# A change to a kernel

A Trainium2 kernel in raw Bass. Each change is traced through the code before it is run; then its result is given, and at the end why.

## The inputs

From the reference program:

~~~python
D_MODEL = 1024
BATCH = 1
SEQ = 256
DEPTH = 1
N_MIXERS = 2
RMS_EPS = 1e-5
SSD_EXPAND = 2
SSD_D_INNER = SSD_EXPAND * D_MODEL
SSD_HEADDIM = 64
SSD_N_HEADS = SSD_D_INNER // SSD_HEADDIM
SSD_N_GROUPS = 4
SSD_HEADS_PER_GROUP = SSD_N_HEADS // SSD_N_GROUPS
SSD_D_STATE = 128
SSD_D_CONV = 4
SSD_CHUNK = 128
SSD_GN = SSD_N_GROUPS * SSD_D_STATE
SSD_CONV_DIM = SSD_D_INNER + 2 * SSD_GN
SSD_IN_DIM = SSD_D_INNER + SSD_CONV_DIM + SSD_N_HEADS
DA_HEAD_DIM = 64
DA_N_HEADS = D_MODEL // (2 * DA_HEAD_DIM)
DA_Q_BLOCK = 128
MEM_LEN = 256
XA_N_HEADS = 4
XA_HEAD_DIM = D_MODEL // XA_N_HEADS
N_EXPERTS = 32
TOP_K = 4
D_FF = D_MODEL
SWIGLU_LIMIT = 7.0
SWIGLU_ALPHA = 1.702
MOE_BLOCK = 256
N_SSD_LAYERS = (DEPTH + N_MIXERS - 1) // N_MIXERS
N_DA_LAYERS = DEPTH // N_MIXERS
kernel_name = 'hybrid_ssd_diffattn_memxattn_moe'
~~~

The reference program's inputs, by name, type and shape:

~~~text
x: float32 [1, 256, 1024]
mem: float32 [1, 256, 1024]
mixer_norm: float32 [1, 1024]
xattn_norm: float32 [1, 1024]
mem_norm: float32 [1, 1024]
ffn_norm: float32 [1, 1024]
ssd_w_in: float32 [1, 1024, 5152]
ssd_conv_w: float32 [1, 4, 3072]
ssd_conv_b: float32 [1, 3072]
ssd_dt_bias: float32 [1, 32]
ssd_a_log: float32 [1, 32]
ssd_d: float32 [1, 32]
ssd_norm: float32 [1, 2048]
ssd_w_out: float32 [1, 2048, 1024]
da_w_qkv: float32 [0, 1024, 3072]
da_lambda_q1: float32 [0, 64]
da_lambda_k1: float32 [0, 64]
da_lambda_q2: float32 [0, 64]
da_lambda_k2: float32 [0, 64]
da_subln: float32 [0, 128]
da_w_o: float32 [0, 1024, 1024]
xa_w_q: float32 [1, 1024, 1024]
xa_w_kv: float32 [1, 1024, 2048]
xa_w_o: float32 [1, 1024, 1024]
moe_w_router: float32 [1, 1024, 32]
moe_b_router: float32 [1, 32]
moe_w_gate_up: float32 [1, 32, 1024, 2048]
moe_b_gate_up: float32 [1, 32, 2048]
moe_w_down: float32 [1, 32, 1024, 1024]
moe_b_down: float32 [1, 32, 1024]
final_norm: float32 [1024]
~~~

## The kernel

This version passes the check below. Parts that the changes do not touch are left out, as marked.

~~~python
from contextlib import ExitStack
import concourse.bass as bass
from concourse import mybir
F32 = mybir.dt.float32
F32R = mybir.dt.float32r
I32 = mybir.dt.int32
U32 = mybir.dt.uint32
ALU = mybir.AluOpType
ACT = mybir.ActivationFunctionType
AX_X = mybir.AxisListType.X
ds = bass.ds
P = 128
SEQ = 256
TC = SEQ // P
D = 1024
KD = D // P
DI = 2048
HEADS, HD, GROUPS, HPG = 32, 64, 4, 8
GW_ = DI // GROUPS
NCONV = 3072 // P
XH, XHD = 4, 256
NE, TOPK = 32, 4
SLOTS = 64
CHUNKS = SEQ // SLOTS
NCOL = NE * CHUNKS
DUMMY = NCOL
PAIRS = NE // 2
MAX_EXTRA = TOPK * SEQ // (SLOTS + 1)
EXTRA_PAIRS = (MAX_EXTRA + 1) // 2
EPS = 1e-5
LIMIT, ALPHA = 7.0, 1.702
WP = 4096
EP = 2048
EPIECES = 12
RSLOTS = 8
HSLOTS = 4
def build(nc, x, mem, mixer_norm, xattn_norm, mem_norm, ffn_norm, w_in, conv_w, conv_b, dt_bias, a_log,
          d_skip, ssd_norm, w_out, xa_w_q, xa_w_kv, xa_w_o, w_router, b_router, w_gate_up, b_gate_up,
          w_down, b_down, final_norm, out):
    with ExitStack() as ctx:
        def sb(name, shape, dt=F32):
            return ctx.enter_context(nc.sbuf_tensor(name, shape, dt))
        def sem(name):
            return ctx.enter_context(nc.semaphore(name))
        def big(name, floats):
            start = -(-nc.sbuf_base // 32) * 32
            return sb(name, [P, floats]), start
        ring, ring_at = big("ring", (RSLOTS + HSLOTS) * EP)
        wring, wring_at = big("wring", 3 * WP)
        mid, mid_at = big("mid", HSLOTS * EP)
        h = sb("h", [P, TC, D])
        sq, sq_at = big("sq", 2048)
        def part(base, first, end, r=None, **sizes):
            v = base[:, first:end]
            return v.rearrange(r, **sizes) if r else v
        lo_ring = nc.alloc_sbuf_tensor_at("lo_ring", [P, HSLOTS * EP], F32R, offset=ring_at + 4 * RSLOTS * EP)
        hi_ring = nc.alloc_sbuf_tensor_at("hi_ring", [P, HSLOTS * EP], F32R, offset=mid_at)
        wlo = nc.alloc_sbuf_tensor_at("wlo", [P, 3 * WP], F32R, offset=wring_at)
        act_lo = nc.alloc_sbuf_tensor_at("act_lo", [P, 6144], F32R, offset=ring_at)
        uth = nc.alloc_sbuf_tensor_at("uth", [P, 4096], F32R, offset=ring_at + 4 * 12288)
        sq_lo = nc.alloc_sbuf_tensor_at("sq_lo", [P, 2048], F32R, offset=sq_at)
        xT = part(mid, 0, 2048, r="p (k s) -> p k s", k=KD)
        memT = part(mid, 2048, 4096, r="p (k s) -> p k s", k=KD)
        kT = part(mid, 4096, 6144, r="p (k s) -> p k s", k=KD)
        vb = part(mid, 6144, 8192, r="p (t n) -> p t n", t=TC)
        zs = part(ring, 0, 4096, r="p (t n) -> p t n", t=TC)
        yb = part(ring, 4096, 8192, r="p (t n) -> p t n", t=TC)
        xd = part(ring, 8192, 12288, r="p (t n) -> p t n", t=TC)
        uTh = part(uth, 0, 4096, r="p (k s) -> p k s", k=16)
        uTl = part(act_lo, 0, 4096, r="p (k s) -> p k s", k=16)
        x3 = "p (k s) -> p k s"
        xz = part(hi_ring, 4096, 6144, r=x3, k=KD), part(sq_lo, 0, 2048, r=x3, k=KD)
        xq = part(hi_ring, 0, 2048, r=x3, k=KD), part(act_lo, 4096, 6144, r=x3, k=KD)
        xo = part(hi_ring, 0, 2048, r=x3, k=KD), part(hi_ring, 2048, 4096, r=x3, k=KD)
        uT = part(ring, 12288, 16384, r="p (k s) -> p k s", k=16)
        bcT = part(ring, 16384, 18432, r="p (k s) -> p k s", k=8)
        cv = part(ring, 18432, 20480, r="p (b m s) -> p b m s", b=4, m=2)
        btok = part(ring, 18432, 18944, r="p (g n) -> p g n", g=GROUPS)
        xde = part(ring, 18944, 19456)
        ytmp = part(ring, 19456, 19968)
        cbm = part(ring, 19968, 20224, r="p (b l) -> p b l", b=2)
        mt = part(ring, 20480, 22528, r="p (b h l) -> p b h l", b=2, h=HPG)
        du = part(ring, 22528, 24576, r="p (b h l) -> p b h l", b=2, h=HPG)
        rows_a = part(ring, 20480, 20608)
        rows_b = part(ring, 20608, 20736)
        bg_rows = part(sq, 0, 512, r="p (n f) -> p n f", n=4)
        xn0 = part(ring, 4096, 6144, r="p (t n) -> p t n", t=TC)
        states = part(sq, 0, 2048, r="p (g n) -> p g n", g=GROUPS)
        xn2 = part(sq, 0, 2048, r="p (t n) -> p t n", t=TC)
        qT = part(sq, 0, 2048, r="p (k s) -> p k s", k=KD)
        g_ffn = part(sq, 0, D)
        mask4 = part(sq, D, D + 2 * NCOL, r="p (t c) -> p t c", t=TC)
        pr = part(ring, 6144, 8192, r="p (t h m) -> p t h m", t=TC, h=XH)
        prT = part(mid, 4096, 6144, r="p (h c s) -> p h c s", h=XH, c=2)
        wslot = [part(wring, WP * s, WP * (s + 1)) for s in range(3)]
        at = [3072]
        def late(n, r=None, **kw):
            v = wring[:, at[0]:at[0] + n]
            at[0] += n
            return v.rearrange(r, **kw) if r else v
        g_fin = late(D)
        xn = late(2048, "p (t n) -> p t n", t=TC)
# ... lines 103 to 151 left out
        ps = [ctx.enter_context(nc.psum_tensor(f"ps{b}", [P, 512], F32)) for b in range(8)]
        (ld_x, ld_mem, ld_rows, ld_small, ld_bg, ld_g, ld_bdn, ld_wdt, ld_wrt, cst_step, cst_done) = (
            sem(n) for n in ("ld_x", "ld_mem", "ld_rows", "ld_small", "ld_bg", "ld_g", "ld_bdn", "ld_wdt",
                             "ld_wrt", "cst_step", "cst_done"))
        w_ready = [sem(f"w_ready{s}") for s in range(3)]
        e_ready = [sem(f"e_ready{s}") for s in range(RSLOTS)]
        (e_used, par_ps, par_sb, std, normed, nt_ps, nt_dve, nt_act, dt_ps, dt_e, dt_s, da_ok, ac_ps,
         u_ps, conv_done, silu_done, z_ps, z_done, xs_ps, xs_done, bt_ps, bt_sb, dec_in, dec_ok) = (
            sem(n) for n in ("e_used", "par_ps", "par_sb", "std", "normed", "nt_ps", "nt_dve",
                             "nt_act", "dt_ps", "dt_e", "dt_s", "da_ok", "ac_ps", "u_ps", "conv_done",
                             "silu_done", "z_ps", "z_done", "xs_ps", "xs_done", "bt_ps", "bt_sb", "dec_in",
                             "dec_ok"))
        (du_ok, prep_ps, diff_ok, cb_ok, exp_ok, mt_ok, main_ps, st_ok, xde_ok, y_read, u_ok, ssu_ok, kv_ps,
         kv_sb, stdu, un_ok, ut_ps, ut_hi, ut_lo, wo_ps, h_ok) = (
            sem(n) for n in ("du_ok", "prep_ps", "diff_ok", "cb_ok", "exp_ok", "mt_ok", "main_ps", "st_ok",
                             "xde_ok", "y_read", "u_ok", "ssu_ok", "kv_ps", "kv_sb", "stdu", "un_ok", "ut_ps",
                             "ut_hi", "ut_lo", "wo_ps", "h_ok"))
        (q_ps, q_sb, sc_ps, nmax, pexp, pn_ok, pT_ps, pT_sb, pv_ps, pv_sb) = (
            sem(n) for n in ("q_ps", "q_sb", "sc_ps", "nmax", "pexp", "pn_ok", "pT_ps", "pT_sb", "pv_ps",
                             "pv_sb"))
        (rt_ps, lmax, rexp, mask_ok, gate_ok, rank_ps, cnt_ps, val_ok, pos_ps, pick_ok, lst_ps, lst_ok) = (
            sem(n) for n in ("rt_ps", "lmax", "rexp", "mask_ok", "gate_ok", "rank_ps", "cnt_ps", "val_ok",
                             "pos_ps", "pick_ok", "lst_ps", "lst_ok"))
        stack_ok, fadd, ld_gf, wh_ok, wl_ok, xz_hi, xz_lo, oh_ok = (
            sem(n) for n in ("stack_ok", "fadd", "ld_gf", "wh_ok", "wl_ok", "xz_hi", "xz_lo", "oh_ok"))
        (hi_ok, lo_ok, hot_ok, gathered, xh_ok, xs_ok, gv_ok, t_ps, gu_free, gb_ok, sg_ok, av_ok, sc_ok, st_ps,
         sT_ok, y_ok, fin_ps, fsum, stdf, o_ok, ld_out) = (
            sem(n) for n in ("hi_ok", "lo_ok", "hot_ok", "gathered", "xh_ok", "xs_ok", "gv_ok", "t_ps",
                             "gu_free", "gb_ok", "sg_ok", "av_ok", "sc_ok", "st_ps", "sT_ok", "y_ok", "fin_ps", "fsum", "stdf", "o_ok", "ld_out"))
        def cols(w, row0, c0):
            return w[row0:row0 + D, c0:c0 + 512].rearrange("(k p) n -> p k n", p=P)
        pieces = [cols(w_in, 0, DI + DI), cols(w_in, 0, DI + DI + 512)]
        pieces += [cols(w_in, 0, DI + 512 * n) for n in range(4)]
        pieces += [cols(w_in, 0, 512 * n) for n in range(4)]
        pieces += [cols(xa_w_kv, 0, 512 * n) for n in range(3)]
        pieces += [cols(w_out, D * k, 512 * n) for k in range(2) for n in range(2)]
        pieces += [cols(xa_w_kv, 0, 512 * 3)]
        pieces += [cols(xa_w_q, 0, 512 * n) for n in range(2)]
        pieces += [cols(xa_w_o, 0, 512 * n) for n in range(2)]
        W_U, W_Z, W_OUT, W_Q, W_O = 0, 6, 13, 18, 20
        KV_PIECE = (10, 11, 12, 17)
        KV_BANK = (0, 1, 0, 1, 0, 1, 0, 7)
        KV_FILL = (2, 1, 1, 1, 1, 1, 1, 1)
        def used(n):
            if n < W_Z:
                return u_ps, 2 * (n - W_U) + 2
            if n < KV_PIECE[0]:
                return z_ps, 2 * (n - W_Z) + 2
            if n in KV_PIECE:
                return kv_ps, 2 * KV_PIECE.index(n) + 2
            if n < W_Q:
                return wo_ps, (1, 2, 5, 6)[n - W_OUT]
            return (q_ps, 2 * (n - W_Q) + 2) if n < W_O else (wo_ps, 9 + n - W_O)
        SPLIT = (6, 7, 8, 9, 13, 14, 15, 16, 18, 19, 20, 21)
        even, odd = ((lo_ring, 2), (lo_ring, 3)), ((lo_ring, 1), (hi_ring, 0))
        late_ = ((lo_ring, 0), (lo_ring, 1)), ((lo_ring, 2), (lo_ring, 3))
        HI_AT = (even, odd, even, odd) + 4 * late_
        HI_FREE = ((), (), ((z_ps, 1), (z_ps, 2)), ((z_ps, 3), (z_ps, 4)), (), (),
                   ((wo_ps, 1),) * 2, ((wo_ps, 2),) * 2, ((wo_ps, 5),) * 2, ((wo_ps, 6),) * 2,
                   ((q_ps, 2),) * 2, ((q_ps, 4),) * 2)
        def w_parts(n, k):
            base, slot = HI_AT[SPLIT.index(n)][k // 4]
            c0 = EP * slot + 512 * (k % 4)
            return base[:, c0:c0 + 512], wlo[:, WP * (n % 3) + 512 * k:WP * (n % 3) + 512 * (k + 1)]
        def w_half(n, half):
            base, slot = HI_AT[SPLIT.index(n)][half]
            c0 = WP * (n % 3) + EP * half
            return wring[:, c0:c0 + EP], base[:, EP * slot:EP * (slot + 1)], wlo[:, c0:c0 + EP]
        def wpiece(n):
            return wslot[n % 3].rearrange("p (k n) -> p k n", k=KD)
        gu_dram = w_gate_up.rearrange("e (k p) (a g n) -> e g a p k n", p=P, a=2, g=2)
        dn_dram = w_down.rearrange("e (k p) n -> e p k n", p=P)
        def view(base, slot, s):
            return base[:, EP * slot:EP * (slot + 1)].rearrange("p (k n) -> p k n", k=4 if s < 8 else 2)
        def raw(n):
            return view(ring, n % RSLOTS, n % EPIECES)
        def split(s):
            return view(hi_ring, s % HSLOTS, s), view(lo_ring, s % HSLOTS, s)
        def load_expert_piece(sp, e, n):
            s = n % EPIECES
            if s < 8:
                k = 4 * (s // 2 % 2)
                src = gu_dram[e, s // 4, s % 2, :, k:k + 4, :]
            else:
                k = 2 * (s - 8)
                src = dn_dram[e, :, k:k + 2, :]
            sp.dma_start(raw(n), src).then_inc(e_ready[n % RSLOTS], 16)
        block = ctx.enter_context(nc.Block())
        @block.sync
        def _(sp):
# ... lines 242 to 267 left out
            sp.wait_ge(wo_ps, 10)
            sp.dma_start(g_fin, final_norm.partition_broadcast(P)).then_inc(ld_gf, 16)
            sp.dma_start(ysb[0:NE, :], b_down).then_inc(ld_bdn, 16)
            with sp.Fori(0, PAIRS - 1, 1) as i:
# ... lines 272 to 291 left out
        def _(pool):
            step = [0]
            def settle(ins):
                ins.then_inc(cst_step, 1)
                step[0] += 1
                pool.wait_ge(cst_step, step[0])
# ... lines 298 to 316 left out
            pool.wait_ge(da_ok, 1)
            pool.wait_ge(z_ps, 8)
            for i in range(2 * GROUPS):
                g, c = i // 2, i % 2
# ... lines 321 to 326 left out
        def _(pe):
            mm, tr = nc.tensor.matmul, nc.tensor.transpose
            def take(n):
                pe.wait_ge(w_ready[n % 3], 16 * (n // 3 + 1))
                return wpiece(n)
# ... lines 332 to 334 left out
            tr(ps[7][:, 128:168], rows_b[0:40, :], ident[0:40, 0:40]).then_inc(par_ps, 1)
            def norm_transposes(n, src, bank0=0, filler=None):
                for t in range(TC):
                    pe.wait_ge(normed, 2 * n + t + 1)
                    for b in range(4):
                        for k in (2 * b, 2 * b + 1):
                            at_ = (k % 2) * SEQ + t * P
                            last = tr(ps[bank0 + b][:, at_:at_ + P], src[:, t, k * P:(k + 1) * P], ident)
                        if t == TC - 1:
                            last.then_inc(nt_ps, 1)
                    if t == 0 and filler:
                        filler(t)
            def await_nt(n):
                pe.wait_ge(nt_dve, 4 * n + 4)
                pe.wait_ge(nt_act, 4 * n + 4)
            norm_transposes(0, xn0)
            await_nt(0)
            def dt_and_biases():
                pe.wait_ge(ld_wdt, 16)
                for t in range(TC):
                    for k in range(KD):
                        last = mm(ps[6][:, HEADS * t:HEADS * (t + 1)], xT[:, k, P * t:P * (t + 1)],
                                  wdt[:, k, :], start=k == 0, stop=k == KD - 1)
                last.then_inc(dt_ps, 1)
                pe.wait_ge(ld_bg, 16)
                for n in range(4):
                    last = tr(ps[5][:, n * P:(n + 1) * P], bg_rows[:, n, :], ident)
                last.then_inc(par_ps, 1)
            def project_T(n, banks, src, done, guard):
                w = take(n)
                for b in range(2):
                    guard(b)
                    for m in range(2):
                        for k in range(KD):
                            c0 = (2 * b + m) * P
                            last = mm(ps[banks[b]][:, SEQ * m:SEQ * (m + 1)], w[:, k, c0:c0 + P], src[:, k, :],
                                      start=k == 0, stop=k == KD - 1)
                    last.then_inc(done, 1)
            def split_tokens(n, t, bank, x_hl, k0=0, ks=range(KD), start=True, stop=True):
                xh, xl = x_hl
                for k in ks:
                    if k % 4 == 0:
                        pe.wait_ge(wl_ok, 2 * SPLIT.index(n) + k // 4 + 1)
                    wh, wl = w_parts(n, k)
                    tok = slice(P * t, P * (t + 1))
                    mm(ps[bank][:, :], xh[:, k0 + k, tok], wh, start=start and k == 0, stop=False)
                    mm(ps[bank][:, :], xh[:, k0 + k, tok], wl, start=False, stop=False)
                    last = mm(ps[bank][:, :], xl[:, k0 + k, tok], wh, start=False, stop=stop and k == KD - 1)
                return last
            for p in range(6):
                project_T(W_U + p, (2 * (p % 2), 2 * (p % 2) + 1), xT, u_ps,
                          lambda b: pe.wait_ge(conv_done, 2 * (p - 2) + b + 1) if p >= 2 else None)
                if p == 0:
                    dt_and_biases()
            def x_tokens(q):
                pe.wait_ge(silu_done, 2 * q + 6)
                for t in range(TC):
                    if q >= 1:
                        pe.wait_ge(xs_done, 2 * (q - 1) + t + 1)
                    for m in range(4):
                        last = tr(ps[4 + t][:, P * m:P * (m + 1)], uT[:, 4 * q + m, P * t:P * (t + 1)], ident)
                    last.then_inc(xs_ps, 1)
            for q in range(4):
                for half in range(2):
                    for t in range(TC):
                        if half == 0:
                            if q >= 2:
                                pe.wait_ge(z_done, 2 * (q - 2) + t + 1)
                            else:
                                pe.wait_ge(conv_done, 9 + 2 * q + t)
                        last = split_tokens(W_Z + q, t, 2 * (q % 2) + t, xz, ks=range(4 * half, 4 * half + 4))
                        if half == 1:
                            last.then_inc(z_ps, 1)
                if q == 0:
                    pe.wait_ge(par_sb, 2)
                    pe.wait_ge(dt_e, 1)
                    norm_transposes(1, vb, 4)
                else:
                    if q == 1:
                        await_nt(1)
# ... lines 415 to 485 left out
            for j in range(8):
# ... lines 487 to 491 left out
                for k in (2 * j, 2 * j + 1):
                    for t in range(TC):
                        at_ = (k % 2) * SEQ + t * P
                        last = tr(ps[(j + 2) % 4][:, at_:at_ + P], yb[:, t, k * P:(k + 1) * P], ident)
                last.then_inc(ut_ps, 1)
            pe.wait_ge(y_read, 8)
            for kh in range(2):
                pe.wait_ge(ut_lo, 4 * kh + 4)
                for n, t in ((0, 0), (0, 1), (1, 0), (1, 1)) if kh == 0 else ((0, 0), (1, 0), (0, 1), (1, 1)):
                    last = split_tokens(W_OUT + 2 * kh + n, t, 4 + 2 * n + t, (uTh, uTl), k0=KD * kh,
                                        start=kh == 0, stop=kh == 1)
                    if t == 1 or kh == 1:
                        last.then_inc(wo_ps, 1)
            keys_values(12)
            keys_values(13)
            pe.wait_ge(kv_sb, 7)
            norm_transposes(2, xn2)
            await_nt(2)
            for a in range(2):
                for b in range(2):
                    for m in range(2):
                        for k in range(KD):
                            if k % 4 == 0:
                                pe.wait_ge(wl_ok, 2 * SPLIT.index(W_Q + a) + k // 4 + 1)
                            wh, wl = w_parts(W_Q + a, k)
                            c0, dst = (2 * b + m) * P, ps[4 + 2 * a + b][:, SEQ * m:SEQ * (m + 1)]
                            mm(dst, wh[:, c0:c0 + P], xq[0][:, k, :], start=k == 0, stop=False)
                            mm(dst, wh[:, c0:c0 + P], xq[1][:, k, :], start=False, stop=False)
                            last = mm(dst, wl[:, c0:c0 + P], xq[0][:, k, :], start=False, stop=k == KD - 1)
                    last.then_inc(q_ps, 1)
            for hd in range(XH):
                pe.wait_ge(q_sb, hd + 1)
                for t in range(TC):
                    for kk in (2 * hd, 2 * hd + 1):
                        last = mm(ps[hd][:, SEQ * t:SEQ * (t + 1)], qT[:, kk, P * t:P * (t + 1)], kT[:, kk, :],
                                  start=kk == 2 * hd, stop=kk == 2 * hd + 1)
                last.then_inc(sc_ps, 1)
            keys_values(14)
            keys_values(15)
            for hd in range(XH):
                if hd == XH - 1:
                    pe.wait_ge(kv_sb, 8)
                pe.wait_ge(pn_ok, 2 * hd + 2)
                for mc in range(2):
                    for t in range(TC):
                        at_ = mc * SEQ + t * P
                        last = tr(ps[4 + hd][:, at_:at_ + P], pr[:, t, hd, P * mc:P * (mc + 1)], ident)
                last.then_inc(pT_ps, 1)
            for hd in range(XH):
                pe.wait_ge(pT_sb, hd + 1)
                for dv in range(2):
                    for mc in range(2):
                        c0 = XHD * hd + P * dv
                        last = mm(ps[hd][:, SEQ * dv:SEQ * (dv + 1)], vb[:, mc, c0:c0 + P], prT[:, hd, mc, :],
                                  start=mc == 0, stop=mc == 1)
                last.then_inc(pv_ps, 1)
# ... lines 548 to 551 left out
            def start_sums(t):
                for n in range(2):
                    mm(ps[4 + 2 * n + t][:, :], ident, h[:, t, 512 * n:512 * (n + 1)], start=True, stop=True)
# ... lines 555 to 565 left out
            mm(ps[1][:, NE:2 * NE], stri, mask[:, 1, :], start=True, stop=False)
            mm(ps[1][:, NE:2 * NE], ones, mask[:, 0, :], start=False, stop=True).then_inc(rank_ps, 1)
            for t in range(TC):
                last = mm(ps[3][:, 64:65], mask4[:, t, :], ones[:, 0:1], start=t == 0, stop=t == TC - 1)
            last.then_inc(cnt_ps, 1)
            def scatter_transpose(bank, count):
                pe.wait_ge(sc_ok, count)
                for t in range(TC):
                    last = tr(ps[bank][:, P * t:P * (t + 1)], scat[:, t, :], ident)
                last.then_inc(st_ps, 1)
            def scatter(j, y_count, t_count):
                pe.wait_ge(y_ok, y_count)
                pe.wait_ge(sT_ok, t_count)
                for n in range(2):
                    for t in range(TC):
                        last = mm(ps[4 + 2 * n + t][:, :], scatT[:, j, P * t:P * (t + 1)],
                                  ysb[:, 512 * n:512 * (n + 1)], start=False, stop=True,
                                  skip_group_check=True)
                return last
            def gather(count):
                pe.wait_ge(hot_ok, count)
                for k in range(KD):
                    for t in range(TC):
                        last = mm(ps[k // 4][:, P * (k % 4):P * (k % 4 + 1)], xn[:, t, P * k:P * (k + 1)],
                                  onehot[:, t, :], start=t == 0, stop=t == TC - 1)
                    if k % 4 == 3:
                        last.then_inc(gathered, 1)
            gather(1)
            pe.wait_ge(stack_ok, 1)
            scatter_transpose(2, 1)
            pe.wait_ge(val_ok, 1)
# ... lines 597 to 607 left out
            def expert_pass(i, j, further):
                def parts(s):
                    pe.wait_ge(lo_ok, 2 * EPIECES * i + (EPIECES * j + s + 1))
                    return split(s)
                if j == 0:
                    pe.wait_ge(xs_ok, 2 * i + (4 if further else 2))
                else:
                    pe.wait_ge(gu_free, 4 * i + 2)
# ... lines 616 to 669 left out
        def _(act):
            def fn(out_, in_, func, **kw):
                return nc.scalar.activation(out_, in_, func, **kw)
# ... lines 673 to 676 left out
            def norm_stats(n, src, junk):
                for t in range(TC):
                    if n >= 2:
                        act.wait_ge(h_ok, 4 * (n - 2) + 2 * t + 2)
                    fn(junk[:, t, :], src[:, t, :], ACT.Square, accum_out=nrm[:, n, t:t + 1])
                    act.drain()
                    fn(nrm[:, n, t:t + 1], nrm[:, n, t:t + 1], ACT.Sqrt, bias=eps[:, 0:1],
                       scale=1.0 / D).then_inc(std, 1)
            def load_sqrt():
                fn(warm[:, 0:1], eps[:, 0:1], ACT.Sqrt)
                act.drain()
            def norm_out(n, dst, gains, bank0=0):
                for k in range(4, KD):
                    act.wait_ge(nt_ps, 4 * n + k // 2 + 1)
                    src = ps[bank0 + k // 2][:, SEQ * (k % 2):SEQ * (k % 2 + 1)]
                    scale = 1.0 if gains is None else parT[:, gains + k:gains + k + 1]
                    fn(dst[:, k, :], src, ACT.Copy, scale=scale).then_inc(nt_act, 1)
            def w_hi(n, half):
                i = SPLIT.index(n)
                act.wait_ge(w_ready[n % 3], 16 * (n // 3 + 1))
                if HI_FREE[i]:
                    signal, count = HI_FREE[i][half]
                    act.wait_ge(signal, count)
                raw_, hi, _ = w_half(n, half)
                fn(hi, raw_, ACT.Copy).then_inc(wh_ok, 1)
            act.wait_ge(cst_done, 1)
            load_sqrt()
            act.wait_ge(ld_x, 32)
            norm_stats(0, h, xn0)
            act.wait_ge(par_sb, 1)
            norm_out(0, xT, g_mix)
            act.wait_ge(ld_small, 64)
            fn(aneg[:, :], small[:, 1, :], ACT.Exp)
            act.wait_ge(dt_e, 1)
            fn(dta[:, :, :], dta[:, :, :], ACT.Exp).then_inc(dt_s, 1)
            act.wait_ge(ld_mem, 16)
            norm_stats(1, vb, part(ring, 8192, 10240, r="p (t n) -> p t n", t=TC))
            for n in range(12):
                if n == 2:
                    act.wait_ge(nt_dve, 4)
                    fn(xz[0], xT[:, :, :], ACT.Copy).then_inc(xz_hi, 1)
                if n in (9, 10):
                    w_hi(W_Z, n - 9)
                act.wait_ge(conv_done, n + 1)
                p, b = n // 2, n % 2
                dst = bcT[:, 4 * p + 2 * b:4 * p + 2 * b + 2, :] if p < 2 else \
                    uT[:, 4 * (p - 2) + 2 * b:4 * (p - 2) + 2 * b + 2, :]
                fn(dst, cv[:, n % 4, :, :], ACT.Silu).then_inc(silu_done, 1)
            act.drain()
            w_hi(W_Z + 1, 0)
            w_hi(W_Z + 1, 1)
            norm_out(1, memT, g_mem, 4)
            for n in range(8):
                q, t = n // 2, n % 2
                act.wait_ge(z_ps, n + 1)
                fn(zs[:, t, 512 * q:512 * (q + 1)], ps[2 * (q % 2) + t][:, :], ACT.Silu).then_inc(z_done, 1)
                if q < 2:
                    w_hi(W_Z + q + 2, t)
            act.wait_ge(bt_ps, 1)
            act.drain()
            fn(btok, ps[7][:, :].rearrange("p (g n) -> p g n", g=GROUPS), ACT.Copy).then_inc(bt_sb, 1)
            act.wait_ge(dec_in, 1)
            fn(dec[:, :, :], dec[:, :, :], ACT.Exp).then_inc(dec_ok, 1)
            def square_u(i):
                g, c = i // 2, i % 2
                u = slice(GW_ * g, GW_ * (g + 1))
                act.wait_ge(u_ok, i + 1)
                fn(zs[:, c, u], yb[:, c, u], ACT.Square, accum_out=ssu[:, i:i + 1])
            def state_out(i):
                if i % 2 == 0:
                    act.wait_ge(main_ps, i + 1)
                    fn(states[:, i // 2, :], ps[6][:, :], ACT.Copy).then_inc(st_ok, 1)
            def kv_out(i):
                act.wait_ge(kv_ps, i + 1)
                src = ps[KV_BANK[i]][:, :]
                if i < 4:
                    fn(kT[:, 2 * i:2 * i + 2, :], src.rearrange("p (m s) -> p m s", m=2),
                       ACT.Copy).then_inc(kv_sb, 1)
                else:
                    n = (i - 4) // 2
                    fn(vb[:, i % 2, 512 * n:512 * (n + 1)], src, ACT.Copy).then_inc(kv_sb, 1)
            for i in range(2 * GROUPS):
                act.wait_ge(diff_ok, i + 1)
# ... lines 760 to 796 left out
            for b in range(4):
                act.wait_ge(q_ps, b + 1)
                fn(qT[:, 2 * b:2 * b + 2, :], ps[4 + b][:, :].rearrange("p (m s) -> p m s", m=2), ACT.Copy,
                   scale=XHD ** -0.5).then_inc(q_sb, 1)
# ... lines 801 to 808 left out
            for hd in range(XH):
                act.wait_ge(pv_ps, hd + 1)
                fn(xo[0][:, 2 * hd:2 * hd + 2, :], ps[hd][:, :].rearrange("p (m s) -> p m s", m=2),
                   ACT.Copy).then_inc(oh_ok, 1)
                if hd >= 2:
                    w_hi(W_O, hd - 2)
# ... lines 815 to 823 left out
            def tokens_hi(count):
                for b in range(2):
                    act.wait_ge(gathered, count + b)
                    fn(xs[:, 4 * b:4 * b + 4, :, 0:SLOTS],
                       ps[b][:, :].rearrange("p (k j s) -> p k j s", k=4, j=2), ACT.Copy).then_inc(xh_ok, 1)
            def scatter_out(j, bank, count):
                act.wait_ge(st_ps, count)
                fn(scatT[:, j, :], ps[bank][:, 0:SEQ], ACT.Copy).then_inc(sT_ok, 1)
            def down_out(used_count):
                act.wait_ge(e_used, used_count)
                for n in range(2):
                    fn(ysb[:, 512 * n:512 * (n + 1)], ps[2 + n][:, :], ACT.Copy).then_inc(y_ok, 1)
            tokens_hi(1)
            scatter_out(1, 2, 1)
            def expert_pass(i, j, further):
                def hi(s):
                    n = EPIECES * j + s
                    act.wait_ge(e_ready[n % RSLOTS], 48 * i + 16 * (n // RSLOTS + 1))
                    act.wait_ge(e_used, 2 * EPIECES * i + (n + 1))
                    fn(split(s)[0], raw(n), ACT.Copy).then_inc(hi_ok, 1)
                def gate_up_out(g):
                    act.wait_ge(e_used, 2 * EPIECES * i + (HSLOTS + EPIECES * j + 4 * g + 4))
                    for a in range(2):
                        c0 = 1024 * g + 512 * a
                        fn(gus[:, c0:c0 + 512], ps[2 * g + a][:, :], ACT.Copy).then_inc(gv_ok, 1)
                for s in range(4):
                    hi(s)
# ... lines 851 to 886 left out
            for t in range(TC):
                act.wait_ge(fadd, t + 1)
                fn(rst[:, 4, t:t + 1], rst[:, 4, t:t + 1], ACT.Sqrt, bias=eps[:, 0:1],
                   scale=1.0 / D).then_inc(stdf, 1)
        @block.vector
        def _(dve):
            v = nc.vector
            dve.wait_ge(cst_done, 1)
            v.tensor_tensor(stack[:, :], ident[:, 0:SLOTS], ident[:, SLOTS:P], ALU.add).then_inc(stack_ok, 1)
            dve.wait_ge(par_ps, 1)
            v.tensor_copy(parT[:, 0:120], ps[7][:, 0:120])
            v.tensor_copy(parT[:, 120:160], ps[7][:, 128:168]).then_inc(par_sb, 1)
            def norm_chunk(n, t, dst, src, gains=None):
                dve.wait_ge(std, 2 * n + t + 1)
                v.reciprocal(rst[:, n, t:t + 1], nrm[:, n, t:t + 1])
                dve.drain()
                if gains is None:
                    v.tensor_scalar(dst[:, t, :], src[:, t, :], rst[:, n, t:t + 1], None,
                                    ALU.mult).then_inc(normed, 1)
                else:
                    v.scalar_tensor_tensor(out=dst[:, t, :], in0=src[:, t, :], scalar=rst[:, n, t:t + 1],
                                           in1=gains, op0=ALU.mult, op1=ALU.mult).then_inc(normed, 1)
            def norm_out(n, dst, gains, bank0=0):
                for k in range(4):
                    dve.wait_ge(nt_ps, 4 * n + k // 2 + 1)
                    src = ps[bank0 + k // 2][:, SEQ * (k % 2):SEQ * (k % 2 + 1)]
                    if gains is None:
                        v.tensor_copy(dst[:, k, :], src).then_inc(nt_dve, 1)
                    else:
                        v.tensor_scalar(dst[:, k, :], src, parT[:, gains + k:gains + k + 1], None,
                                        ALU.mult).then_inc(nt_dve, 1)
            for t in range(TC):
                norm_chunk(0, t, xn0, h)
            norm_out(0, xT, g_mix)
            dve.wait_ge(dt_ps, 1)
            dve.wait_ge(ld_small, 64)
            v.tensor_tensor(dtv[:, :, :], ps[6][:, 0:64].rearrange("p (t n) -> p t n", t=TC),
                            small[:, 0, :].unsqueeze(1).to_broadcast([P, TC, HEADS]), ALU.add)
            dve.drain()
            v.tensor_scalar(dta[:, :, :], dtv[:, :, :], 0.0, None, ALU.min)
            dve.drain()
            v.tensor_scalar(dtv[:, :, :], dtv[:, :, :], 0.0, None, ALU.max)
            dve.drain()
            v.tensor_tensor(dta[:, :, :], dta[:, :, :], dtv[:, :, :], ALU.subtract).then_inc(dt_e, 1)
            dve.wait_ge(dt_s, 1)
            v.tensor_scalar(dtb_[:, :, :], dta[:, :, :], 2.0, None, ALU.add)
            dve.drain()
            v.reciprocal(dtb_[:, :, :], dtb_[:, :, :])
            dve.drain()
            v.tensor_tensor(dta[:, :, :], dta[:, :, :], dtb_[:, :, :], ALU.mult)
            dve.drain()
            v.tensor_tensor(dtb_[:, :, :], dta[:, :, :], dta[:, :, :], ALU.mult)
            dve.drain()
            v.tensor_scalar(acm[:, :, :], dtb_[:, :, :], 1.0 / 17, None, ALU.mult)
            for n in (15, 13, 11, 9, 7, 5, 3):
                dve.drain()
# ... lines 943 to 947 left out
            dve.drain()
            v.scalar_tensor_tensor(out=dtv[:, :, :], in0=dta[:, :, :], scalar=2.0, in1=dtv[:, :, :],
                                   op0=ALU.mult, op1=ALU.add)
            dve.drain()
            for t in range(TC):
                last = v.scalar_tensor_tensor(out=dta[:, t, :], in0=dtv[:, t, :], scalar=-1.0, in1=aneg[:, :],
                                              op0=ALU.mult, op1=ALU.mult)
            last.then_inc(da_ok, 1)
            dve.wait_ge(par_ps, 2)
            v.tensor_copy(bguT[:, :], ps[5][:, :]).then_inc(par_sb, 1)
            def w_lo(n, half):
                raw_, hi, lo_ = w_half(n, half)
                dve.wait_ge(wh_ok, 2 * SPLIT.index(n) + half + 1)
                v.tensor_tensor(lo_, raw_, hi.bitcast(F32), ALU.subtract).then_inc(wl_ok, 1)
            for n in range(12):
                if n == 4:
                    dve.wait_ge(xz_hi, 1)
                    v.tensor_tensor(xz[1], xT[:, :, :], xz[0].bitcast(F32), ALU.subtract).then_inc(xz_lo, 1)
                if n == 8:
                    for t in range(TC):
                        norm_chunk(1, t, vb, vb)
                if n >= 10:
                    w_lo(W_Z, n - 10)
                p, b = n // 2, n % 2
                c0 = (16 + 4 * p if p < 2 else 4 * (p - 2)) + 2 * b
                dve.wait_ge(u_ps, n + 1)
                if n >= 4:
                    dve.wait_ge(silu_done, n - 3)
                for m in range(2):
                    w = convw_c + 3 * NCONV + c0 + m
                    v.tensor_scalar(cv[:, n % 4, m, :], ps[2 * (p % 2) + b][:, SEQ * m:SEQ * (m + 1)],
                                    parT[:, w:w + 1], parT[:, convb_c + c0 + m:convb_c + c0 + m + 1],
                                    ALU.mult, ALU.add)
                for j in (2, 1, 0):
                    dve.drain()
                    for m in range(2):
                        w = convw_c + j * NCONV + c0 + m
                        back = 3 - j
                        src = ps[2 * (p % 2) + b][:, SEQ * m:SEQ * (m + 1) - back]
                        last = v.scalar_tensor_tensor(out=cv[:, n % 4, m, back:], in0=src,
                                                      scalar=parT[:, w:w + 1], in1=cv[:, n % 4, m, back:],
                                                      op0=ALU.mult, op1=ALU.add)
                last.then_inc(conv_done, 1)
            w_lo(W_Z + 1, 0)
            w_lo(W_Z + 1, 1)
            norm_out(1, memT, g_mem, 4)
            def by_head(ap):
                return ap.rearrange("p (j d) -> p j d", d=HD)
            def spread(ap):
                return ap.unsqueeze(2).to_broadcast([P, HPG, HD])
# ... lines 998 to 1009 left out
            v.tensor_copy(dec[:, 1, :], acm[:, 1, :])
            v.tensor_tensor(dec[:, 0, :], ps[6][:, 64:96], acm[:, 0, :], ALU.subtract).then_inc(dec_in, 1)
            def decays(i):
                g, c = i // 2, i % 2
                dve.wait_ge(prep_ps, i + 1)
                v.tensor_tensor(cbm[:, i % 2, :], ps[4][:, 0:P], tri, ALU.mult).then_inc(cb_ok, 1)
                for j in range(HPG):
                    hcol = HPG * g + j
                    last = v.tensor_scalar(mt[:, i % 2, j, :], ps[2 + j // 4][:, P * (j % 4):P * (j % 4 + 1)],
                                           acm[:, c, hcol:hcol + 1], 0.0, ALU.subtract, ALU.min)
                last.then_inc(diff_ok, 1)
# ... lines 1021 to 1045 left out
            for i in range(2 * GROUPS):
                g, c = i // 2, i % 2
                gs = slice(GW_ * g, GW_ * (g + 1))
                v.tensor_scalar(yb[:, c, gs], yb[:, c, gs], rsu[:, i:i + 1], None, ALU.mult).then_inc(un_ok, 1)
            w_lo(W_OUT, 0)
            w_lo(W_OUT, 1)
# ... lines 1052 to 1063 left out
            def add_out(first, t):
                for n in range(2):
                    dve.wait_ge(wo_ps, first + 2 * t + n)
                    r = h[:, t, 512 * n:512 * (n + 1)]
                    v.tensor_tensor(r, r, ps[4 + 2 * n + t][:, :], ALU.add).then_inc(h_ok, 1)
# ... lines 1069 to 1072 left out
            for b in range(4):
                dve.wait_ge(nt_act, 8 + b + 1)
                for k in (2 * b, 2 * b + 1):
                    last = v.scalar_tensor_tensor(out=xq[1][:, k, :], scalar=parT[:, g_xa + k:g_xa + k + 1],
                                                  in0=ps[b][:, SEQ * (k % 2):SEQ * (k % 2 + 1)],
                                                  in1=xq[0][:, k, :].bitcast(F32), op0=ALU.mult, op1=ALU.subtract)
                last.then_inc(nt_dve, 1)
            w_lo(W_Q, 1)
            w_lo(W_Q + 1, 0)
# ... lines 1082 to 1097 left out
            for hd in range(XH):
                dve.wait_ge(oh_ok, hd + 1)
                dst = slice(2 * hd, 2 * hd + 2)
                v.tensor_tensor(xo[1][:, dst, :], ps[hd][:, :].rearrange("p (m s) -> p m s", m=2),
                                xo[0][:, dst, :].bitcast(F32), ALU.subtract).then_inc(pv_sb, 1)
                if hd >= 2:
                    w_lo(W_O, hd - 2)
# ... lines 1105 to 1118 left out
            dve.drain()
            v.tensor_scalar(gsum[:, :, 0], mx8[:, :, 0], -1.0, None, ALU.mult).then_inc(lmax, 1)
            for t in range(TC):
                v.max_index(ix8[:, t, :], mx8[:, t, :], lg[:, t, :])
# ... lines 1123 to 1154 left out
            def one_hot(column):
                for j in range(2):
                    for t in range(TC):
                        last = v.tensor_scalar(onehot[:, t, SLOTS * j:SLOTS * (j + 1)], iota[:, 0:SLOTS],
                                               rank[:, t, ds(column[j], 1)], None, ALU.is_equal)
                last.then_inc(hot_ok, 1)
            def tokens_lo(count):
                for b in range(2):
                    dve.wait_ge(xh_ok, count + b)
                    v.tensor_tensor(xs[:, 4 * b:4 * b + 4, :, SLOTS:2 * SLOTS],
                                    ps[b][:, :].rearrange("p (k j s) -> p k j s", k=4, j=2),
                                    xs[:, 4 * b:4 * b + 4, :, 0:SLOTS].bitcast(F32), ALU.subtract).then_inc(xs_ok, 1)
            one_hot([0, 1])
            v.memset(scat[:, :, :], 0.0)
# ... lines 1169 to 1183 left out
            def expert_pass(i, j, further, column, expert):
                def lo(s):
                    n = EPIECES * j + s
                    hi, lo_ = split(s)
                    dve.wait_ge(hi_ok, 2 * EPIECES * i + (n + 1))
                    v.tensor_tensor(lo_, raw(n), hi.bitcast(F32), ALU.subtract).then_inc(lo_ok, 1)
                dve.wait_ge(st_ps, 2 * i + (j + 1))
                for t in range(TC):
# ... lines 1192 to 1196 left out
                for g in range(2):
# ... lines 1198 to 1203 left out
                    dve.drain()
                    v.tensor_scalar(gu[:, g, 0:4, :], gu[:, g, 0:4, :], LIMIT, None, ALU.min).then_inc(gb_ok, 1)
                    v.tensor_scalar(gu[:, g, 4:8, :], gu[:, g, 4:8, :], LIMIT, -LIMIT, ALU.min, ALU.max)
                dve.drain()
# ... lines 1208 to 1218 left out
                for g in range(2):
                    v.tensor_tensor(act_s[:, 4 * g:4 * g + 4, SLOTS:2 * SLOTS],
                                    act_f[:, 4 * g:4 * g + 4, :], act_s[:, 4 * g:4 * g + 4, 0:SLOTS].bitcast(F32),
                                    ALU.subtract).then_inc(av_ok, 1)
                lo(10)
                lo(11)
# ... lines 1225 to 1231 left out
            with dve.Fori(0, EXTRA_PAIRS, 1) as q:
                with dve.If(extra > 2 * q):
# ... lines 1234 to 1241 left out
                    for j in range(2):
                        expert_pass(i, j, True, column[j], expert[j])
            dve.wait_ge(ld_gf, 16)
            for t in range(TC):
                dve.wait_ge(fsum, t + 1)
                v.tensor_tensor(rst[:, 4, t:t + 1], nrm[:, 4 + t, 0:1], nrm[:, 4 + t, 1:2], ALU.add).then_inc(fadd, 1)
            for t in range(TC):
                dve.wait_ge(stdf, t + 1)
# ... lines 1250 to 1256 left out
_INS = ["x", "mem", "mixer_norm", "xattn_norm", "mem_norm", "ffn_norm", "ssd_w_in", "ssd_conv_w", "ssd_conv_b",
# ... lines 1258 to 1260 left out
def kernel(**inputs):
# ... lines 1262 to 1266 left out
    for name in _INS:
# ... lines 1268 to 1271 left out
        args.append(nc.dram_tensor(f"in_{name}", a.shape, mybir.dt.from_np(a.dtype), kind="ExternalInput").ap())
    args.append(nc.dram_tensor("out", (SEQ, D), F32, kind="ExternalOutput").ap())
# ... lines 1274 to 1277 left out
~~~

## The check

Each version is built for the chip and then run in the instruction-level simulator with its race detector on. The run must end, and the outputs must be finite and agree with the reference within bounds. A version can fail by a data race, a semaphore race, a deadlock, NaN or inf, wrong values, a read of memory that it has not written, or a refusal by the build. The simulator fills memory that was never written with NaN and refuses most reads of bytes that still belong to an earlier tile.

## Change 1, to the kernel above

~~~diff
--- before.py
+++ after.py
@@ -83,7 +83,7 @@
         du = part(ring, 22528, 24576, r="p (b h l) -> p b h l", b=2, h=HPG)
         rows_a = part(ring, 20480, 20608)
         rows_b = part(ring, 20608, 20736)
-        bg_rows = part(sq, 0, 512, r="p (n f) -> p n f", n=4)
+        bg_rows = part(ring, 10240, 10752, r="p (n f) -> p n f", n=4)
         xn0 = part(ring, 4096, 6144, r="p (t n) -> p t n", t=TC)
         states = part(sq, 0, 2048, r="p (g n) -> p g n", g=GROUPS)
         xn2 = part(sq, 0, 2048, r="p (t n) -> p t n", t=TC)
@@ -172,8 +172,8 @@
         (rt_ps, lmax, rexp, mask_ok, gate_ok, rank_ps, cnt_ps, val_ok, pos_ps, pick_ok, lst_ps, lst_ok) = (
             sem(n) for n in ("rt_ps", "lmax", "rexp", "mask_ok", "gate_ok", "rank_ps", "cnt_ps", "val_ok",
                              "pos_ps", "pick_ok", "lst_ps", "lst_ok"))
-        stack_ok, fadd, ld_gf, wh_ok, wl_ok, xz_hi, xz_lo, oh_ok = (
-            sem(n) for n in ("stack_ok", "fadd", "ld_gf", "wh_ok", "wl_ok", "xz_hi", "xz_lo", "oh_ok"))
+        stack_ok, fadd, ld_gf, wh_ok, wl_ok, xz_hi, oh_ok = (
+            sem(n) for n in ("stack_ok", "fadd", "ld_gf", "wh_ok", "wl_ok", "xz_hi", "oh_ok"))
         (hi_ok, lo_ok, hot_ok, gathered, xh_ok, xs_ok, gv_ok, t_ps, gu_free, gb_ok, sg_ok, av_ok, sc_ok, st_ps,
          sT_ok, y_ok, fin_ps, fsum, stdf, o_ok, ld_out) = (
             sem(n) for n in ("hi_ok", "lo_ok", "hot_ok", "gathered", "xh_ok", "xs_ok", "gv_ok", "t_ps",
@@ -202,11 +202,12 @@
             if n < W_Q:
                 return wo_ps, (1, 2, 5, 6)[n - W_OUT]
             return (q_ps, 2 * (n - W_Q) + 2) if n < W_O else (wo_ps, 9 + n - W_O)
-        SPLIT = (6, 7, 8, 9, 13, 14, 15, 16, 18, 19, 20, 21)
+        SPLIT = (2, 3, 4, 5, 6, 7, 8, 9, 13, 14, 15, 16, 18, 19, 20, 21)
         even, odd = ((lo_ring, 2), (lo_ring, 3)), ((lo_ring, 1), (hi_ring, 0))
+        over_zs = (act_lo, 0), (act_lo, 1)
         late_ = ((lo_ring, 0), (lo_ring, 1)), ((lo_ring, 2), (lo_ring, 3))
-        HI_AT = (even, odd, even, odd) + 4 * late_
-        HI_FREE = ((), (), ((z_ps, 1), (z_ps, 2)), ((z_ps, 3), (z_ps, 4)), (), (),
+        HI_AT = (even, over_zs, even, over_zs) + (even, odd, even, odd) + 4 * late_
+        HI_FREE = ((), (), ((u_ps, 6),) * 2, ((u_ps, 8),) * 2, ((u_ps, 10),) * 2, (), ((z_ps, 1), (z_ps, 2)), ((z_ps, 3), (z_ps, 4)), (), (),
                    ((wo_ps, 1),) * 2, ((wo_ps, 2),) * 2, ((wo_ps, 5),) * 2, ((wo_ps, 6),) * 2,
                    ((q_ps, 2),) * 2, ((q_ps, 4),) * 2)
         def w_parts(n, k):
@@ -381,8 +382,21 @@
                     mm(ps[bank][:, :], xh[:, k0 + k, tok], wl, start=False, stop=False)
                     last = mm(ps[bank][:, :], xl[:, k0 + k, tok], wh, start=False, stop=stop and k == KD - 1)
                 return last
+            def split_T(n, banks, x_hl, done, guard):
+                for b in range(2):
+                    guard(b)
+                    for m in range(2):
+                        for k in range(KD):
+                            if k % 4 == 0:
+                                pe.wait_ge(wl_ok, 2 * SPLIT.index(n) + k // 4 + 1)
+                            wh, wl = w_parts(n, k)
+                            c0, dst = (2 * b + m) * P, ps[banks[b]][:, SEQ * m:SEQ * (m + 1)]
+                            mm(dst, wh[:, c0:c0 + P], x_hl[0][:, k, :], start=k == 0, stop=False)
+                            mm(dst, wh[:, c0:c0 + P], x_hl[1][:, k, :], start=False, stop=False)
+                            last = mm(dst, wl[:, c0:c0 + P], x_hl[0][:, k, :], start=False, stop=k == KD - 1)
+                    last.then_inc(done, 1)
             for p in range(6):
-                project_T(W_U + p, (2 * (p % 2), 2 * (p % 2) + 1), xT, u_ps,
+                (project_T if p < 2 else split_T)(W_U + p, (2 * (p % 2), 2 * (p % 2) + 1), xT if p < 2 else xz, u_ps,
                           lambda b: pe.wait_ge(conv_done, 2 * (p - 2) + b + 1) if p >= 2 else None)
                 if p == 0:
                     dt_and_biases()
@@ -508,17 +522,7 @@
             norm_transposes(2, xn2)
             await_nt(2)
             for a in range(2):
-                for b in range(2):
-                    for m in range(2):
-                        for k in range(KD):
-                            if k % 4 == 0:
-                                pe.wait_ge(wl_ok, 2 * SPLIT.index(W_Q + a) + k // 4 + 1)
-                            wh, wl = w_parts(W_Q + a, k)
-                            c0, dst = (2 * b + m) * P, ps[4 + 2 * a + b][:, SEQ * m:SEQ * (m + 1)]
-                            mm(dst, wh[:, c0:c0 + P], xq[0][:, k, :], start=k == 0, stop=False)
-                            mm(dst, wh[:, c0:c0 + P], xq[1][:, k, :], start=False, stop=False)
-                            last = mm(dst, wl[:, c0:c0 + P], xq[0][:, k, :], start=False, stop=k == KD - 1)
-                    last.then_inc(q_ps, 1)
+                split_T(W_Q + a, (4 + 2 * a, 5 + 2 * a), xq, q_ps, lambda b: None)
             for hd in range(XH):
                 pe.wait_ge(q_sb, hd + 1)
                 for t in range(TC):
@@ -705,6 +709,9 @@
             norm_stats(0, h, xn0)
             act.wait_ge(par_sb, 1)
             norm_out(0, xT, g_mix)
+            act.wait_ge(nt_dve, 4)
+            act.drain()
+            fn(xz[0], xT[:, :, :], ACT.Copy).then_inc(xz_hi, 1)
             act.wait_ge(ld_small, 64)
             fn(aneg[:, :], small[:, 1, :], ACT.Exp)
             act.wait_ge(dt_e, 1)
@@ -712,11 +719,8 @@
             act.wait_ge(ld_mem, 16)
             norm_stats(1, vb, part(ring, 8192, 10240, r="p (t n) -> p t n", t=TC))
             for n in range(12):
-                if n == 2:
-                    act.wait_ge(nt_dve, 4)
-                    fn(xz[0], xT[:, :, :], ACT.Copy).then_inc(xz_hi, 1)
-                if n in (9, 10):
-                    w_hi(W_Z, n - 9)
+                if n in (1, 2, 3, 4, 5, 6, 7, 8, 9, 10):
+                    w_hi(2 + (n - 1) // 2, (n - 1) % 2)
                 act.wait_ge(conv_done, n + 1)
                 p, b = n // 2, n % 2
                 dst = bcT[:, 4 * p + 2 * b:4 * p + 2 * b + 2, :] if p < 2 else \
@@ -918,6 +922,8 @@
             for t in range(TC):
                 norm_chunk(0, t, xn0, h)
             norm_out(0, xT, g_mix)
+            dve.wait_ge(xz_hi, 1)
+            v.tensor_tensor(xz[1], xT[:, :, :], xz[0].bitcast(F32), ALU.subtract)
             dve.wait_ge(dt_ps, 1)
             dve.wait_ge(ld_small, 64)
             v.tensor_tensor(dtv[:, :, :], ps[6][:, 0:64].rearrange("p (t n) -> p t n", t=TC),
@@ -960,14 +966,11 @@
                 dve.wait_ge(wh_ok, 2 * SPLIT.index(n) + half + 1)
                 v.tensor_tensor(lo_, raw_, hi.bitcast(F32), ALU.subtract).then_inc(wl_ok, 1)
             for n in range(12):
-                if n == 4:
-                    dve.wait_ge(xz_hi, 1)
-                    v.tensor_tensor(xz[1], xT[:, :, :], xz[0].bitcast(F32), ALU.subtract).then_inc(xz_lo, 1)
                 if n == 8:
                     for t in range(TC):
                         norm_chunk(1, t, vb, vb)
-                if n >= 10:
-                    w_lo(W_Z, n - 10)
+                if n >= 2:
+                    w_lo(2 + (n - 2) // 2, (n - 2) % 2)
                 p, b = n // 2, n % 2
                 c0 = (16 + 4 * p if p < 2 else 4 * (p - 2)) + 2 * b
                 dve.wait_ge(u_ps, n + 1)
~~~

### Trace

1. Hunks in order.
 - `bg_rows` moves from `sq` 0..512 to `ring` 10240..10752 (floats).
 - Semaphore `xz_lo` is removed.
 - `SPLIT` gains pieces 2 to 5 in front. `HI_AT` and `HI_FREE` gain four entries, and piece 6 gains the wait `(u_ps, 10)`.
 - PE: `split_T` is added. Pieces 2 to 5 use it with `xz`, banks 0 to 3 and `u_ps`. The q projection calls it with banks 4 to 7 and `q_ps`.
 - ACT: the `xz[0]` copy moves to just after `norm_out(0)`, and `w_hi` runs at n = 1..10.
 - DVE: the `xz[1]` subtraction moves to just after `norm_out(0)`, and `w_lo` runs at n = 2..11.

2. Do the tables line up? `SPLIT` has 16 entries. `late_` holds two entries, so `4 * late_` is 8, and `HI_AT` is 4 + 4 + 8 = 16. `HI_FREE` has two empty, u_ps 6, 8, 10, one empty, two z_ps, two empty, four wo_ps and two q_ps: 16. Piece 2 has no wait, 3 none, 4 waits u_ps 6, 5 waits 8, 6 waits 10, 7 none, 8 z_ps 1 and 2. Pieces 13 and up keep their old pairings. The tables agree.

3. Order of increments. `wh_ok` and `wl_ok` count by `SPLIT.index`, so production must follow that order. ACT `w_hi(2 + (n - 1) // 2, (n - 1) % 2)`: n=1 gives (2,0), n=2 (2,1), n=5 (4,0), n=10 (6,1). DVE `w_lo(2 + (n - 2) // 2, (n - 2) % 2)`: n=2 gives (2,0), n=6 (4,0), n=11 (6,1). Both then go on to piece 7. Each semaphore has one producer engine and no index is skipped.

4. Where do the hi parts land? `lo_ring` starts at ring float 16384, so slots 2 and 3 are 20480..24576. `cv` is 18432..20480 and is not touched by `even`. `over_zs` is ring 0..4096. `xn0` starts at 4096, so it does not overlap.
 The rows at 20480..20736 are read by PE transposes that end in `par_ps`; ACT passed `act.wait_ge(par_sb, 1)`, which follows that. `mt` and `du` also sit at 20480 and above, but the visible pool work there comes after `pool.wait_ge(z_ps, 8)`. `zs` is first written after `z_ps` 1, and PE finishes piece 5 before that. Does anything in the omitted view definitions share these bytes? Those lines are not printed.

5. Reuse of the hi slots. Piece 4 overwrites piece 2's halves: `u_ps` 6 is the end of piece 2 (2·2+2). Piece 5 over piece 3: 8. Piece 6 over piece 4: 10. DVE's read of the old hi part precedes `wl_ok`, which PE waited for before those matmuls, so that read is ordered too. Piece 7's `odd` takes `lo_ring` slot 1 (all of `cv`) and mid 0..2048 (`xT`). It runs after ACT's twelfth silu and `act.drain()`. By then `conv_done` is 12, hence `u_ps` 12, so all PE reads of `xT` are over. Each overwrite has its wait.

6. Raw weights. `wlo` shares bytes with `wring`, slot n % 3, so DVE overwrites the raw half after ACT read it: `dve.wait_ge(wh_ok, ...)`. `used(n)` for n < 6 is `u_ps` 2n+2, after PE's last read of that slot. The load loop itself is omitted; the wait value offered by `used` is right. ACT waits `16 * (n // 3 + 1)`: piece 2 needs 16 on w_ready[2], piece 3 needs 32 on w_ready[0].

7. Is there a cycle among ACT, DVE and PE?
 - First trips: PE pieces 0 and 1 need only loads, giving `u_ps` 4. DVE n=0,1 give conv_done 2. ACT n=1 does w_hi(2,0) after conv_done 1; n=2 does w_hi(2,1) after conv_done 2. DVE n=2 takes w_lo(2,0) and needs u_ps 3; n=3 takes w_lo(2,1) and needs u_ps 4. Piece 2 has wl_ok 2 with guards conv_done 1 and 2, so u_ps reaches 6.
 - Middle: ACT n=3 does w_hi(3,0) after conv_done 3; w_ready[0] 32 needs u_ps 2. ACT n=4 does (3,1) after conv_done 4. DVE n=4 needs wh_ok 3, u_ps 5 and silu_done 1; n=5 needs wh_ok 4, u_ps 6 and silu_done 2. ACT n=5 (after conv_done 5) needs u_ps 6. DVE n=6 needs wh_ok 5 and u_ps 7; piece 3 needs wl_ok 4, from DVE n=5.
 - Late: ACT n=7 needs u_ps 8, and piece 3 b=1 has guard conv_done 4. DVE n=8 adds `norm_chunk(1)`, whose `std` comes before ACT's loop; it needs wh_ok 7 from ACT n=7, and u_ps 9, for which piece 4 needs wl_ok 6 (DVE n=7).
 - Last: ACT n=9 needs u_ps 10, with guard conv_done 6. DVE n=10 needs u_ps 11, and piece 5 needs wl_ok 8 (DVE n=9). DVE n=11 takes (6,1) from ACT n=10, after conv_done 10.
 Every wait looks backward; no cycle.

8. The early `xz` pair. ACT: `act.wait_ge(nt_dve, 4)` covers `xT` k 0..3 and `act.drain()` covers its own k 4..7. The copy writes mid 4096..6144, where `kT` is written later by `kv_out`; `vb` starts at 6144. DVE waits `xz_hi`, which follows both halves, and writes `sq` 0..2048. The old tenant `bg_rows` is gone from `sq`, which is why it moved. `states`, `xn2` and `qT` come later. ACT's new wait depends only on DVE's `norm_out(0)`, which needs nothing later from ACT.

9. With `xz_lo` gone, what orders PE's reads of `xz[1]`? The write carries no increment. The Trainium skill says the VectorE queue is strict FIFO, and its VectorE page says the next op starts only once the pipe empties unless not held. Between that write and `w_lo(2,0)`, which posts the first `wl_ok`, stand many `dve.drain()` calls, so the write is complete before `wl_ok` 1. `split_T` waits `wl_ok` before its first matmul, and `xz[0]` follows through `xz_hi`. No printed line waits on `xz_lo`; omitted lines cannot be judged.

10. `bg_rows` at 10240..10752. ACT's junk for `norm_stats(1, ...)` is 8192..10240 and ends just below. `xd` covers it, but its tokens come through `xs_ps`, posted by PE after the four transposes of `bg_rows`. The load uses the same name and PE waits `ld_bg`. Closed as far as printed.

11. PSUM and operands. In `split_T` each bank takes m=0 columns 0..256 to completion and then m=1. The PSUM page says `first_mm` clears the bits of the whole bank, but m=0 accumulates no further by then. Guards are `conv_done` 2(p-2)+b+1, read while p holds its current value. Operands are F32R on both sides, with [128,128] stationary and 256 moving columns. The q calls give banks 4,5 and 6,7, identical to `4 + 2 * a + b`. Three products keep the error at hi/lo split size, dropping only lo·lo.

12. Weighing. No fault appears on the printed lines. The riskiest new access is ACT writing piece 4's hi part over piece 2's, closed by `((u_ps, 6),) * 2`; next is the unsignalled `xz[1]` write, closed by the drains before `wl_ok`. What remains is hidden tenants of ring 0..4096 and 20480..24576, and small numerical drift. The forecast is that the version passes.

Verdict before the run: it passes the check (chance of passing: 82 in 100).

### Result

The version passed the check.

## Why change 1 passed

A near version failed with a data race:

~~~text
RaceCondition: Single-core race (core 0)
READ(mid) without proper synchronization with prior op WRITE(mid) which is Activation instruction #10, but this READ is only synchronized with Activation instructions through #9.
Prior Instruction I-3308 : ACT Activation wait:S[nt_ps]>=3 out=[dt.float32@mid_set+1024:[[8192, 128], [1, 256]]] in=[dt.float32@ps2_set:[[512, 128], [1, 256]], 0, dt.float32@parT_set+124:[[160, 128], [1, 1]], 0] func=ActivationFunctionType.Copy  update:S[nt_act]++1
[cut]
~~~

From that version to this one:

~~~diff
--- before.py
+++ after.py
@@ -84,5 +84,5 @@
         rows_a = part(ring, 20480, 20608)
         rows_b = part(ring, 20608, 20736)
-        bg_rows = part(sq, 0, 512, r="p (n f) -> p n f", n=4)
+        bg_rows = part(ring, 10240, 10752, r="p (n f) -> p n f", n=4)
         xn0 = part(ring, 4096, 6144, r="p (t n) -> p t n", t=TC)
         states = part(sq, 0, 2048, r="p (g n) -> p g n", g=GROUPS)
@@ -711,4 +711,5 @@
             norm_out(0, xT, g_mix)
             act.wait_ge(nt_dve, 4)
+            act.drain()
             fn(xz[0], xT[:, :, :], ACT.Copy).then_inc(xz_hi, 1)
             act.wait_ge(ld_small, 64)
~~~

The easiest place to break is the moved copy `fn(xz[0], xT[:, :, :], ACT.Copy)`. It reads all eight k blocks of `xT`. DVE wrote k 0 to 3, covered by `act.wait_ge(nt_dve, 4)`. ACT itself wrote k 4 to 7 in `norm_out(0, xT, g_mix)`, just before. That semaphore says nothing about ACT's own writes; `act.drain()` is what orders them.

The near version lacked that drain. Its message names the write: `mid` at offset 1024, which is k 4 times 256, from `ps2`, waiting `nt_ps` at 3. By `4 * n + k // 2 + 1`, that is n 0, k 4. The read is not named; it is likely the `xz[0]` copy, the next ACT instruction that reads `xT`.

The rule comes from the message: on ACT, being later on the same engine does not count as synchronisation with an earlier write. The Bass rules agree that same-engine waits are often required. The ScalarE pages state no completion rule, though the VectorE page measures a stale ScalarE accumulator output.

In the kernel before the change the copy stood at `n == 2`, after `norm_stats(1, ...)`, whose `act.drain()` came between. Moving the copy ahead of that call removed this cover, and the added drain restores it.

The trace in hindsight. The forecast was right. Step 8 decided it: it splits `xT` into k 0 to 3, covered by `nt_dve`, and k 4 to 7, covered by ACT's own drain, which is the pair the near run points at. The table lengths (16), the `w_hi` and `w_lo` pieces, and the `u_ps` and `conv_done` counts recount as stated. Step 12 ranked the piece 4 overwrite as riskiest, ahead of this read. Steps 4, 6, 9 and 10 rested partly on left-out views, loads and waits; the pass settles those doubts for the simulator only. The chip was not run.

To carry over. When a read is moved earlier on an engine and covers bytes that this engine wrote itself, check that a drain or a wait that covers its own write still stands between; a semaphore from the other producer covers only that producer's part, unless that producer had waited for this engine's write before it signalled.
